# A change to a kernel

A Trainium2 kernel in Tile. Each change is traced through the code before it is run; then its result is given, and at the end why.

## The inputs

From the reference program:

~~~python
D_MODEL = 1024
BATCH = 1
SEQ = 256
DEPTH = 1
N_META = 16
CHUNK = 128
META_PAD = (-N_META) % CHUNK
RET_HEADS = 8
RET_DK = 64
RET_DV = 128
RET_QK_W = RET_HEADS * RET_DK
RET_V_W = RET_HEADS * RET_DV
MLA_HEADS = 8
MLA_Q_RANK = 384
MLA_KV_RANK = 256
MLA_NOPE = 64
MLA_ROPE = 32
MLA_DV = 64
MLA_QK = MLA_NOPE + MLA_ROPE
D_FF = ((-(-8 * D_MODEL // 3) + 255) // 256) * 256
ROPE_BASE = 10000.0
RMS_EPS = 1e-6
GN_EPS = 1e-5
SPLIT_SIZES = (RET_QK_W, RET_QK_W, RET_V_W, RET_V_W, MLA_Q_RANK, MLA_KV_RANK, MLA_ROPE, D_MODEL, D_MODEL)
SPLIT_IDX = tuple(int(s) for s in np.cumsum(SPLIT_SIZES)[:-1])
D_IN = int(sum(SPLIT_SIZES))
DEPTH_2 = 2
N_EVEN = (DEPTH_2 + 1) // 2
N_ODD = DEPTH_2 // 2
MIX_W = D_MODEL
A_WIDTH = MIX_W // 2
A_GROUPS = 8
A_GDIM = A_WIDTH // A_GROUPS
B_WIDTH = MIX_W // 2
B_HEADS = 8
B_HDIM = B_WIDTH // B_HEADS
QBLOCK = 128
C_HEADS = 4
C_V = MIX_W // C_HEADS
C_QK = C_V // 2
C_CHUNK = 128
CONV_W = 4
D_FF_2 = 4 * D_MODEL
EPS = 1e-6
def setup_inputs(seed=0):
    out = dict(first_inputs(seed))
    for name, value in second_inputs(seed + 1).items():
        if name != "x":
            out[name + "_2"] = value
    return out
def setup_inputs(seed=0):
    import zlib
    import numpy as np
    out = dict(_drawn_inputs(seed))
    spreads = {}
    factors = {'norm_mix_w': 2.985,
     'ret_gn_w': 6.405,
     'mla_q_norm_w': 8.0,
     'mla_kv_norm_w': 8.0,
     'norm_ffn_w': 3.245,
     'sg_ln_g_2': 3.972,
     'sg_ln_b_2': 8.0,
     'sb_q_norm_g_2': 5.48,
     'sb_k_norm_g_2': 5.459,
     'od_conv_b_2': 8.0,
     'od_i_b_2': 64.0,
     'od_out_norm_g_2': 3.643}
    for name, (base, spread) in spreads.items():
        noise = np.random.default_rng([zlib.crc32(name.encode()), seed]).standard_normal(out[name].shape)
        drawn = base * np.exp(spread * noise) if base else spread * noise
        out[name] = jnp.asarray(drawn.astype(out[name].dtype))
    for name, factor in factors.items():
        out[name] = (out[name] * factor).astype(out[name].dtype)
    return out
~~~

## The kernel

This version passes the check below. Parts that the changes do not touch are left out, as marked.

~~~python
import numpy as np
from contextlib import ExitStack
import concourse.bass as bass
import concourse.tile as tile
from concourse import mybir
F32 = mybir.dt.float32
F32R = mybir.dt.float32r
I32 = mybir.dt.int32
AF = mybir.ActivationFunctionType
ALU = mybir.AluOpType
AX = mybir.AxisListType
PSUM = bass.MemoryType.PSUM
D = 1024
T = 256
NM = 16
NA = T + NM
KT = [(0, 96), (96, 96), (192, 80)]
D_FF = 2816
BLK = 1024
SHIFT = 28
_S = np.cumsum([0, 512, 512, 1024, 1024, 384, 256, 32, 1024, 1024])
RQ, RK, RV, RG, CQ, CKV, KR, GRET, GMLA = [int(v) for v in _S[:-1]]
W_NAMES = ["w_in", "w_ret_out", "w_uq", "w_uk", "w_uv", "w_mla_out", "w_o", "w_ffn_gate", "w_ffn_up",
           "w_ffn_down", "ev_w_in_2", "ev_w_out_2", "mlp_w1_2", "mlp_w2_2", "od_w_in_2", "od_w_out_2"]
def _fm(name, layer, k0, nk, cols, group=2):
    out = []
    for g in range(0, len(cols), group):
        for kt in range(nk):
            for c in cols[g:g + group]:
                out.append((name, layer, k0 + kt * 128, c))
    return out
def _nat(name, layer, nk, c0, n):
    out = []
    for c in range(c0, c0 + n, 512):
        for kt in range(nk):
            out.append((name, layer, kt * 128, np.arange(c, c + 512)))
    return out
def _cols(c0, n):
    return [np.arange(c, c + 128) for c in range(c0, c0 + n, 128)]
def _uq_cols():
    nope = [np.concatenate([np.arange(h * 96, h * 96 + 64) for h in (2 * f, 2 * f + 1)]) for f in range(4)]
    rope = [np.concatenate([np.arange(h * 96 + 64, h * 96 + 96) for h in range(4 * f, 4 * f + 4)]) for f in range(2)]
    return nope + rope
def stream_plan():
    p = []
    p += _fm("w_in", 0, 0, 8, _cols(CKV, 256))
    p += [("w_in", 0, kt * 128, np.arange(KR, KR + 32)) for kt in range(8)]
    p += _fm("w_in", 0, 0, 8, _cols(CQ, 384), 3)
    p += _fm("w_in", 0, 0, 8, _cols(RK, 512), 1)
    p += _fm("w_in", 0, 0, 8, _cols(RQ, 512))
    p += _fm("w_in", 0, 0, 8, _cols(RV, 1024), 1)
    p += _fm("w_uk", 0, 0, 2, _cols(0, 512), 1)
    p += _nat("w_uv", 0, 2, 0, 512)
    p += _fm("w_uq", 0, 0, 3, _uq_cols())
    p += _nat("w_in", 0, 8, RG, 1024)
    p += _fm("w_in", 0, 0, 8, _cols(GRET, 1024))
    p += _fm("w_in", 0, 0, 8, _cols(GMLA, 1024))
    for g in range(4):
        p += _fm("w_ret_out", 0, 0, 8, _cols(g * 256, 256))
        p += _fm("w_mla_out", 0, 0, 4, _cols(g * 256, 256))
    p += _fm("w_o", 0, 0, 8, _cols(0, 1024))
    for f in range(22):
        for kt in range(8):
            for w in ("w_ffn_gate", "w_ffn_up"):
                p.append((w, 0, kt * 128, np.arange(f * 128, f * 128 + 128)))
    p += _fm("w_ffn_down", 0, 0, 22, _cols(0, 1024))
    p += _fm("ev_w_in_2", 0, 0, 8, _cols(1024, 512))
    p += _nat("ev_w_in_2", 0, 8, 512, 512)
    p += _fm("ev_w_in_2", 0, 0, 8, _cols(1536, 512))
    p += _fm("ev_w_in_2", 0, 0, 8, _cols(0, 512))
    p += _nat("ev_w_in_2", 0, 8, 2048, 512)
    p += _fm("ev_w_out_2", 0, 0, 4, _cols(0, 1024), 8)
    p += _fm("ev_w_out_2", 0, 512, 4, _cols(0, 1024))
    p += _fm("mlp_w1_2", 0, 0, 8, _cols(0, 4096))
    p += _fm("mlp_w2_2", 0, 0, 32, _cols(0, 1024))
    gates = np.full(64, -1)
    gates[0:4] = 3072 + np.arange(4)
    gates[32:36] = 3076 + np.arange(4)
    for h in range(4):
        p += _fm("od_w_in_2", 0, 0, 8, _cols(h * 128, 128) + _cols(512 + h * 128, 128))
        if h == 0:
            p += [("od_w_in_2", 0, kt * 128, gates) for kt in range(8)]
    p += _nat("od_w_in_2", 0, 8, 1024, 1024)
    p += _fm("od_w_in_2", 0, 0, 8, _cols(2048, 1024))
    p += _fm("od_w_out_2", 0, 0, 6, _cols(0, 1024), 8)
    p += _fm("od_w_out_2", 0, 768, 2, _cols(0, 1024))
    p += _fm("mlp_w1_2", 1, 0, 8, _cols(0, 4096))
    p += _fm("mlp_w2_2", 1, 0, 32, _cols(0, 768))
    p += _fm("mlp_w2_2", 1, 0, 32, _cols(768, 256), 1)
    return p
def place(plan):
    pos, offs = 0, []
    for _, _, _, cols in plan:
        w = len(cols)
        if pos // BLK != (pos + w - 1) // BLK:
            pos = (pos // BLK + 1) * BLK
        offs.append(pos)
        pos += w
    return offs, -(-pos // BLK)
PLAN = stream_plan()
OFFS, NBLK = place(PLAN)
def pack_weights(inp):
    out = np.zeros((128, NBLK * BLK), np.float32)
    for (name, layer, k0, cols), o in zip(PLAN, OFFS):
        w = inp[name][layer]
        if cols[0] >= 0 and cols[-1] - cols[0] == len(cols) - 1:
            out[:, o:o + len(cols)] = w[k0:k0 + 128, cols[0]:cols[-1] + 1]
        else:
            ok = np.nonzero(cols >= 0)[0]
            out[:, o + ok] = w[k0:k0 + 128, cols[ok]]
    return np.ascontiguousarray(out.reshape(128, NBLK, BLK).transpose(1, 0, 2))
VEC = [("g1", 8), ("gn", 8), ("qn", 3), ("kvn", 2), ("g2", 8), ("gf", 8), ("gm0", 8), ("gp0", 8), ("gm1", 8),
       ("gp1", 8), ("qg", 1), ("kg", 1), ("cw", 32), ("cb", 8), ("ib", 1), ("fb", 1), ("og", 8), ("df", 8), ("db", 8)]
# ... lines 114 to 117 left out
NVEC = _o
def _ft(v):
    return v.reshape(-1, 128).T
def pack_vec(i):
    rep = lambda v: np.broadcast_to(v[None], (128, v.shape[0]))
    d = {"g1": _ft(i["norm_mix_w"][0]), "gn": _ft(i["ret_gn_w"][0]), "qn": _ft(i["mla_q_norm_w"][0]),
         "kvn": _ft(i["mla_kv_norm_w"][0]), "g2": _ft(i["norm_ffn_w"][0]), "gf": _ft(i["norm_final_w"]),
         "gm0": _ft(i["mix_norm_g_2"][0]), "gp0": _ft(i["mlp_norm_g_2"][0]), "gm1": _ft(i["mix_norm_g_2"][1]),
         "gp1": _ft(i["mlp_norm_g_2"][1]), "qg": np.tile(i["sb_q_norm_g_2"][0], 2)[:, None],
         "kg": np.tile(i["sb_k_norm_g_2"][0], 2)[:, None],
         "cw": i["od_conv_w_2"][0].reshape(4, 8, 128).transpose(2, 1, 0).reshape(128, 32),
         "cb": _ft(i["od_conv_b_2"][0]), "ib": np.repeat(i["od_i_b_2"][0], 32)[:, None],
         "fb": np.repeat(i["od_f_b_2"][0], 32)[:, None], "og": _ft(i["od_out_norm_g_2"][0]),
         "df": rep(i["ret_decay_fwd"][0]), "db": rep(i["ret_decay_bwd"][0])}
    return np.ascontiguousarray(np.concatenate([d[n] for n, _ in VEC], 1))
def pack_even(i):
    w = i["sg_w_2"][0].transpose(2, 0, 1).reshape(128, 1024)
    b = np.repeat(i["sg_b_2"][0].reshape(4, 2, 1, 128), 64, 2).reshape(4, 128, 128).transpose(1, 0, 2).reshape(128, 512)
    g = np.broadcast_to(i["sg_ln_g_2"][0][None], (128, 512))
    c = np.broadcast_to(i["sg_ln_b_2"][0][None], (128, 512))
    return np.ascontiguousarray(np.concatenate([w, b, g, c], 1))
def constants():
    a = np.arange(128)
    k, m = a[:, None], a[None, :]
    eye = (k == m)
    rotm = np.zeros((128, 128))
# ... lines 144 to 147 left out
    tri01 = (k <= m)
    h4 = np.arange(4)[None, :]
    sel4 = (k == 32 * h4)
    spi = (k == h4)
# ... lines 152 to 162 left out
NCST = _o
def tables():
    pos = np.arange(NA, dtype=np.float32)
    def t(dim):
        half = dim // 2
        inv = (10000.0 ** (-np.arange(half) / half)).astype(np.float32)
        ang = (pos[:, None] * inv[None, :].astype(np.float32)).astype(np.float32)
        f = np.arange(128) % half
        return np.cos(ang).T[f], np.sin(ang).T[f]
# ... lines 172 to 176 left out
    rel = (q - 176 - p).astype(np.float32)
    return np.concatenate([cr, sr, cm, sm, np.maximum(rel, 0), np.maximum(-rel, 0)], 1).astype(np.float32)
class K:
    def __init__(s, ctx, tc, ap):
        s.tc, s.nc, s.ap = tc, tc.nc, ap
        E = ctx.enter_context
        s.p_const = E(tc.tile_pool(name="const", bufs=1))
        s.p_raw = E(tc.tile_pool(name="raw", bufs=5))
        s.p_hl = E(tc.tile_pool(name="hl", bufs=4))
        s.p_slot = E(tc.tile_pool(name="slot", bufs=1))
        s.p_wk = E(tc.tile_pool(name="wk", bufs=1))
        s.p_sm = E(tc.tile_pool(name="sm", bufs=4))
        s.ps_st = E(tc.tile_pool(name="psst", bufs=4, space=PSUM))
        s.ps_sd = E(tc.tile_pool(name="pssd", bufs=4, space=PSUM))
        s.cst = s.p_const.tile([128, 864], F32, name="cst")[:, :NCST]
        s.vec = s.p_const.tile([128, 192], F32, name="vec")[:, :NVEC]
        s.x = s.p_const.tile([128, 8, NA], F32, name="x")
        uv = lambda t: t[:, 12:12 + 2560].rearrange("p (k n) -> p k n", k=8)[:, :, :NA]
        s.uH = uv(s.p_const.tile([128, 2688], F32R, name="uH"))
        s.uL = uv(s.p_const.tile([128, 2688], F32R, name="uL"))
        s.si = 0
        s.blk = -1
        s.loaded = 0
        s.raws = []
        s.steps = []
        s.every = s.acc = 0.0
    def side(s, steps, every):
        s.steps += steps
        s.every = every
    def tick(s, n=1.0):
        s.acc += n
        while s.steps and s.acc >= s.every:
            s.acc -= s.every
            s.steps.pop(0)()
        if not s.steps:
            s.acc = 0.0
    def drain(s):
        while s.steps:
            s.steps.pop(0)()
    def c(s, n, a=0, b=None):
        o, w = COFF[n]
        return s.cst[:, o + a:o + (w if b is None else b)]
    def v(s, n, i=0, k=1):
        o, _ = VOFF[n]
        return s.vec[:, o + i:o + i + k]
    WK = {"e512": (512, 4), "w512": (544, 4), "w256": (272, 4), "ss": (512, 2), "sq": (544, 2), "rb": (256, 2), "rrb": (256, 1), "P": (288, 4), "cva": (256, 1), "cvb": (256, 1)}
    def wk(s, w=512, tag="w512"):
        z, bufs = s.WK[tag]
        return s.p_wk.tile([128, z], F32, tag=tag, name=tag, bufs=bufs)[:, :w]
    def slot(s, i, shape, dt=F32, off=None):
        if off is None:
            off = SHIFT if dt == F32R else 0
        n = 1
        for d in shape[1:]:
            n *= d
        t = s.p_slot.tile([shape[0], -(-(n + off) // 64) * 64], dt, tag=f"s{i}", name=f"s{i}")[:, off:off + n]
        names = "abcd"[:len(shape) - 1]
        if len(names) == 1:
            return t
        return t.rearrange(f"p ({' '.join(names)}) -> p {' '.join(names)}", **dict(zip(names, shape[1:])))
    def sm(s, w, tag="sm"):
        return s.p_sm.tile([128, w], F32, tag=tag, name=tag, bufs=2 if w >= 8 else 4)
    def pst(s):
        return s.ps_st.tile([128, 512], F32, tag="st", name="st")
    def psd(s):
        return s.ps_sd.tile([128, 512], F32, tag="sd", name="sd")
    def mm(s, out, l, r, start, stop):
        s.nc.tensor.matmul(out, lhsT=l, rhs=r, start=start, stop=stop, skip_group_check=True)
    def transpose(s, out, a, n=128):
        s.nc.tensor.transpose(out, a, s.c("eye", 0, n)[:n])
    def take(s, name, width):
        n, _, _, cols = PLAN[s.si]
        assert n == name and len(cols) == width, (n, name, len(cols), width)
        o = OFFS[s.si]
        s.si += 1
        nc = s.nc
        if o // BLK != s.blk:
            s.blk = o // BLK
            if s.blk >= s.loaded:
                s.load()
            raw = s.raws.pop(0)
            s.H = s.p_hl.tile([128, BLK], F32R, tag="H", name="H")
            s.L = s.p_hl.tile([128, BLK], F32R, tag="L", name="L")
            n = 512 if s.blk < 2 else BLK
            for c in range(0, BLK, n):
                s.h_copy = nc.scalar.copy(s.H[:, c:c + n], raw[:, c:c + n])
                nc.vector.tensor_sub(s.L[:, c:c + n], raw[:, c:c + n], s.H[:, c:c + n].bitcast(F32))
        q = o % BLK
        return s.H[:, q:q + width], s.L[:, q:q + width]
    def load(s, n=BLK):
        raw = s.p_raw.tile([128, BLK], F32, tag="raw", name="raw")
        for c in range(0, BLK, n):
            s.nc.sync.dma_start(out=raw[:, c:c + n], in_=s.ap["wpack"][s.loaded][:, c:c + n])
        s.raws.append(raw)
        s.loaded += 1
    def mm3(s, out, wh, wl, xh, xl, first, last):
        s.mm(out, wh, xh, first, False)
        s.mm(out, wh, xl, False, False)
        s.mm(out, wl, xh, False, last)
    def fm(s, names, nk, outs, H, L, width=128, starts=None, k0=0, last=True):
        for kt in range(k0, nk):
            for i, (n, o) in enumerate(zip(names, outs)):
                wh, wl = s.take(n, width)
                s.mm3(o, wh, wl, H(kt), L(kt), kt == 0 and (starts is None or starts[i]), last and kt == nk - 1)
                s.tick(width / 128.0)
    def fm2(s, name, nk, H, L, name2=None):
        p = s.pst().rearrange("p (f n) -> p f n", f=2)
        s.fm((name, name2 or name), nk, (p[:, 0], p[:, 1]), H, L, starts=(True, False))
        return p
    def nat(s, name, nk, H, L, rows, width=512):
        ps = [s.pst() for _ in rows]
        for kt in range(nk):
            wh, wl = s.take(name, width)
            for p, (t0, n) in zip(ps, rows):
                h, l = H(kt)[:, t0:t0 + n], L(kt)[:, t0:t0 + n]
                s.mm(p[:n], h, wh, kt == 0, False)
                s.mm(p[:n], l, wh, False, False)
                s.mm(p[:n], h, wl, False, kt == nk - 1)
            s.tick(2.0 * len(rows))
        return ps
    def split(s, hi, lo, src):
        s.nc.scalar.copy(hi, src)
        s.nc.vector.tensor_sub(lo, src, hi.bitcast(F32))
    def split_scaled(s, hi, lo, src, g):
        s.nc.scalar.activation(hi, src, AF.Copy, scale=g)
        s.nc.vector.scalar_tensor_tensor(lo, src, g, hi.bitcast(F32), ALU.mult, ALU.subtract)
    def rpow(s, out, ms, scale, eps, n):
        nc = s.nc
        t = s.sm(16, "rp")[:out.shape[0], :n]
        nc.vector.tensor_scalar(t, ms, scale, eps, ALU.mult, ALU.add)
        nc.gpsimd.tensor_tensor(out, t, s.c("mhalf", 0, n)[:out.shape[0]], ALU.pow)
    def u_tile(s, kt, g, m=NM):
        s.split_scaled(s.uH[:, kt, m:], s.uL[:, kt, m:], s.x[:, kt, m:], g)
    def stats(s, ss, k2, src=None):
        nc = s.nc
        xs = s.x[:, k2:k2 + 2, NM:] if src is None else src
        v = lambda t: t.rearrange("p (a n) -> p a n", a=2)[:, :, :T]
        if k2 == 0:
            nc.gpsimd.tensor_mul(ss, xs, xs)
        elif k2 < 6:
            q = v(s.wk(2 * NA, "sq"))
            nc.gpsimd.tensor_mul(q, xs, xs)
            nc.gpsimd.tensor_add(ss, ss, q)
            if k2 == 4:
                nc.gpsimd.tensor_add(ss[:, 0], ss[:, 0], ss[:, 1])
        else:
            q = v(s.wk(2 * NA, "sq"))
            nc.vector.tensor_mul(q, xs, xs)
            nc.vector.tensor_add(q[:, 0], q[:, 0], q[:, 1])
            nc.vector.tensor_add(ss[:, 0], ss[:, 0], q[:, 0])
    def colsum(s, parts, tiles):
        p = s.psd()
        for j, (t0, n) in enumerate(tiles):
            for a, z in enumerate(parts):
                s.mm(p[:n, j:j + 1], z[:, t0:t0 + n], s.c("one"), a == 0, a == len(parts) - 1)
        return p
    def bcast(s, out, cols, tiles, m=128):
        p = s.psd()
        for j, (t0, n) in enumerate(tiles):
            s.mm(p[:m, t0:t0 + n], cols[:n, j:j + 1].to_broadcast([n, m]), s.c("eye", 0, n)[:n], True, True)
        nt = tiles[-1][0] + tiles[-1][1]
        if out is None:
            return p[:m, :nt]
        s.nc.scalar.copy(out, p[:m, :nt])
    TT = [(0, 128), (128, 128)]
    def new_ss(s):
        return s.wk(2 * T, "ss").rearrange("p (a n) -> p a n", a=2)
    def rstd(s):
        r = s.sm(2, "rstd")
        rb = s.wk(T, "rb")
        ss = s.ss
        def a():
            p = s.colsum([ss[:, 0]], s.TT)
            s.rpow(r, p[:, 0:2], 1.0 / D, 1e-6, 2)
        s.side([a, lambda: s.bcast(rb, r, s.TT)], 4)
        return r, rb
    def U(s, m=NM):
        return (lambda kt: s.uH[:, kt, m:]), (lambda kt: s.uL[:, kt, m:])
    def b2(s, rb):
        n = rb.shape[1]
        return rb.rearrange("p (o n) -> p o n", o=1).to_broadcast([128, 2, n])
    def mixer1(s):
        nc, ap = s.nc, s.ap
        dma = nc.sync.dma_start
        one = s.sm(1, "warm")
        wz = s.wk(256, "w256")
        nc.vector.memset(wz, 0.0)
        pz = s.psd()
        wz = wz.bitcast(F32R)
        for i in range(WARM):
            s.mm(pz[:, 0:256], wz[:, 0:128], wz, True, True)
        nc.gpsimd.memset(one, 1.0)
        nc.scalar.activation(one, one, AF.Exp)
        tabs = s.slot(17, [128, 4 * NA])
        rel = s.slot(18, [128, 896])
        dma(out=s.x[:, 0:2], in_=ap["xT"][:, 0:2])
        dma(out=s.vec, in_=ap["vec"])
        s.load(512)
        dma(out=s.x[:, 2:4], in_=ap["xT"][:, 2:4])
        dma(out=s.x[:, 4:6], in_=ap["xT"][:, 4:6])
        s.load(512)
        dma(out=s.x[:, 6:8], in_=ap["xT"][:, 6:8])
        s.load()
        dma(out=s.cst, in_=ap["cst"])
        dma(out=tabs, in_=ap["tabs"][:, :4 * NA])
        s.load()
        dma(out=rel, in_=ap["tabs"][:, 4 * NA:])
        s.load()
        tab = [tabs[:, i * NA:(i + 1) * NA] for i in range(4)]
        relp, relm = rel[:, :448], rel[:, 448:]
        H, L = s.U(0)
        Ht, Lt = s.U()
        for kt in range(8):
            s.u_tile(kt, s.v("g1", kt), 0)
        ckvH = s.slot(0, [128, 2, NA], F32R)
        ckvL = s.slot(1, [128, 2, NA], F32R)
        ps = [s.pst()[:, :NA], s.pst()[:, :NA]]
        s.fm(("w_in",) * 2, 8, ps, H, L)
        sq = s.slot(5, [128, 2, NA])
        for f in range(2):
            s.split_scaled(ckvH[:, f], ckvL[:, f], ps[f], s.v("kvn", f))
            nc.scalar.activation(sq[:, f], ps[f], AF.Square)
        nc.gpsimd.tensor_add(sq[:, 0], sq[:, 0], sq[:, 1])
        pkr = s.pst()[:32, :NA]
        s.fm(("w_in",), 8, (pkr,), H, L, 32)
        sg, sv = s.slot(2, [128, 4, NA]), s.slot(7, [128, 2, NA])
        for k2 in (0, 2):
            nc.gpsimd.tensor_mul(sg[:, k2:k2 + 2], s.x[:, k2:k2 + 2], s.x[:, k2:k2 + 2])
        nc.gpsimd.tensor_add(sg[:, 0:2], sg[:, 0:2], sg[:, 2:4])
        with s.tc.issue_after(s.h_copy.ins):
            for q, k2 in ((sv, 4), (sg[:, 2:4], 6)):
                nc.scalar.activation(q, s.x[:, k2:k2 + 2], AF.Square)
        for q in (sg[:, 0:2], sg[:, 2:4]):
            nc.vector.tensor_add(sv, sv, q)
        nc.vector.tensor_add(sv[:, 0], sv[:, 0], sv[:, 1])
        akr = s.wk()[:32, :NA]
        nc.scalar.copy(akr, pkr)
        r96 = s.p_const.tile([128, 3], F32, name="r96")
        r128 = s.p_const.tile([128, 2], F32, name="r128")
        rb = s.p_const.tile([128, NA], F32, name="rb1")
        cosr = s.p_const.tile([128, NA], F32, name="cosr")
        sinr = s.p_const.tile([128, NA], F32, name="sinr")
        Km = [s.slot(3, [96, 4, NA]), s.slot(4, [96, 4, NA])]
        rk96 = s.p_const.tile([128, 3], F32, name="rk96")
        rkb = s.p_const.tile([128, NA], F32, name="rkb")
        def factors():
            p = s.colsum([sv[:, 0]], KT + [(NM, 128), (NM + 128, 128)])
            t96 = s.sm(4, "t96")
            nc.vector.memset(t96, 1.0)
            nc.vector.tensor_scalar(t96[:96, 0:2], p[:96, 0:2], 1.0 / D, 1e-6, ALU.mult, ALU.add)
            nc.vector.tensor_scalar(t96[:80, 2:3], p[:80, 2:3], 1.0 / D, 1e-6, ALU.mult, ALU.add)
            nc.gpsimd.tensor_tensor(r96, t96[:, 0:3], s.c("mhalf", 0, 3), ALU.pow)
            s.rpow(r128, p[:, 3:5], 1.0 / D, 1e-6, 2)
        def factors2():
            s.bcast(rb, r96, KT)
            nc.vector.tensor_mul(cosr, tab[0], rb)
            nc.vector.tensor_mul(sinr, tab[1], rb)
        def kv_factor():
            p = s.colsum([sq[:, 0]], KT)
            r2 = s.sm(3, "r2")
            nc.vector.tensor_mul(r2, r96, r96)
            t = s.sm(4, "t96")
            nc.vector.memset(t, 1.0)
            nc.vector.scalar_tensor_tensor(t[:96, 0:2], p[:96, 0:2], 1.0 / 256, r2[:96, 0:2], ALU.mult, ALU.mult)
            nc.vector.scalar_tensor_tensor(t[:80, 2:3], p[:80, 2:3], 1.0 / 256, r2[:80, 2:3], ALU.mult, ALU.mult)
            nc.vector.tensor_scalar_add(t[:, 0:3], t[:, 0:3], 1e-6)
            nc.gpsimd.tensor_tensor(t[:, 0:3], t[:, 0:3], s.c("mhalf", 0, 3), ALU.pow)
            nc.vector.tensor_mul(rk96, t[:, 0:3], r96)
        def kv_factor2():
            s.bcast(rkb, rk96, KT)
        def key_rope():
            p2 = s.psd()[:32, :NA]
            s.mm(p2, s.c("rotm", 0, 32)[:32], akr, True, True)
            t1 = s.wk()[:32, :NA]
            nc.vector.tensor_mul(t1, akr, tab[2][:32])
            t2 = s.wk()[:32, :NA]
            nc.vector.tensor_mul(t2, p2, tab[3][:32])
            nc.vector.tensor_add(t1, t1, t2)
            nc.vector.tensor_mul(Km[0][64:96, 0], t1, rb[:32])
            o3 = lambda z, n: z.rearrange("p (o n) -> p o n", o=1).to_broadcast([z.shape[0], n, z.shape[1]])
            nc.gpsimd.tensor_copy(Km[0][64:96, 1:4], o3(Km[0][64:96, 0], 3))
            nc.gpsimd.tensor_copy(Km[1][64:96, 0:4], o3(Km[0][64:96, 0], 4))
        s.side([factors, factors2, kv_factor, key_rope, kv_factor2], 6)
        cqH = s.slot(6, [128, 3, T], F32R)
        cqL = s.slot(16, [128, 3, T], F32R)
        pq = s.pst().rearrange("p (f n) -> p f n", f=2)
        pq2 = s.pst()[:, :T]
        s.fm(("w_in",) * 3, 8, (pq[:, 0], pq[:, 1], pq2), Ht, Lt, starts=(True, False, True))
        sqq = s.slot(15, [128, 3, T])
        for f, z in enumerate((pq[:, 0], pq[:, 1], pq2)):
            s.split_scaled(cqH[:, f], cqL[:, f], z, s.v("qn", f))
            nc.scalar.activation(sqq[:, f], z, AF.Square)
        nc.gpsimd.tensor_add(sqq[:, 0], sqq[:, 0], sqq[:, 1])
        nc.gpsimd.tensor_add(sqq[:, 0], sqq[:, 0], sqq[:, 2])
        qs = s.p_const.tile([128, 2], F32, name="qs")
        nqs = s.p_const.tile([128, 2], F32, name="nqs")
        def q_factor():
            p = s.colsum([sqq[:, 0]], s.TT)
            r2 = s.sm(2, "r2")
            nc.vector.tensor_mul(r2, r128, r128)
            t = s.sm(4, "t96")[:, 0:2]
            nc.vector.scalar_tensor_tensor(t, p[:, 0:2], 1.0 / 384, r2, ALU.mult, ALU.mult)
            nc.vector.tensor_scalar_add(t, t, 1e-6)
            nc.gpsimd.tensor_tensor(t, t, s.c("mhalf", 0, 2), ALU.pow)
            nc.vector.scalar_tensor_tensor(qs, t, 96.0 ** -0.5, r128, ALU.mult, ALU.mult)
            nc.vector.tensor_scalar_mul(nqs, qs, -1.0)
        s.side([q_factor], 6)
        rk = s.slot(7, [128, 4, NA])
        for f in range(4):
            p = s.pst()[:, :NA]
            s.fm(("w_in",), 8, (p,), H, L)
            sw = s.wk()[:, :NA]
            for b in range(0, 128, 32):
                nc.scalar.activation(sw[b ^ 32:(b ^ 32) + 32], p[b:b + 32], AF.Copy, scale=0.125)
            t1 = s.wk()[:, :NA]
            nc.vector.scalar_tensor_tensor(t1, p, 0.125, cosr, ALU.mult, ALU.mult)
# ... lines 493 to 495 left out
        ee = s.p_const.tile([128, 16], F32, name="ee")
        nc.scalar.activation(ee, s.v("df", 0, 16), AF.Exp)
        nc.gpsimd.tensor_scalar(ee, ee, -1.0, None, ALU.mult)
        Ems = {}
        def decay(g):
            Em = Ems[g] = s.slot(10 + g % 2, [128, 2, 448])
            for i in range(2):
                h = 2 * g + i
                w = s.wk(448, "sq")[:96]
                nc.scalar.activation(Em[:96, i], relp[:96], AF.Exp, scale=ee[:96, h:h + 1])
                nc.scalar.activation(w, relm[:96], AF.Exp, scale=ee[:96, 8 + h:9 + h])
                nc.gpsimd.tensor_mul(Em[:96, i], Em[:96, i], w)
        for g in range(2):
            ps = s.fm2("w_in", 8, Ht, Lt)
            sw = s.wk().rearrange("p (f n) -> p f n", f=2)
            for b in range(0, 128, 32):
                nc.scalar.copy(sw[b ^ 32:(b ^ 32) + 32], ps[b:b + 32])
            t1 = s.wk().rearrange("p (f n) -> p f n", f=2)
            nc.vector.tensor_mul(t1, ps, s.b2(cosr[:, NM:]))
# ... lines 515 to 518 left out
        comb = s.p_const.tile([128, 2, 8], F32, name="comb")
        Vcs, Ss = {}, {}
        def center(g, i, vt):
            def f():
                if i == 0:
                    Vcs[g] = s.slot(12 + g % 2, [96, 2, 3, 128])
                Vc = Vcs[g]
                pv = s.psd()[:96, :384].rearrange("p (j d) -> p j d", j=3)
                for j in range(3):
                    s.transpose(pv[:, j], vt[:, 96 * j:96 * j + 96])
                vm = s.sm(3, "vmean")[:96]
                nc.vector.tensor_reduce(vm, pv, AX.X, ALU.add)
                vm3 = vm.rearrange("p (j o) -> p j o", o=1).to_broadcast([96, 3, 128])
                nc.vector.scalar_tensor_tensor(Vc[:, i], vm3, -1.0 / 128, pv, ALU.mult, ALU.add)
            return f
        KSs, QSs = {}, {}
        def stack(g):
            def f():
                KS = KSs[g] = s.slot((2, 20)[g % 2], [128, 2, NA], F32R)
                QS = QSs[g] = s.slot((9, 5)[g % 2], [128, 2, 2, T], F32R)
                for e in range(2):
                    r, o = slice(64 * e, 64 * e + 64), slice(64 - 64 * e, 128 - 64 * e)
                    nc.scalar.copy(KS[r, e], rk[r, g])
                    nc.scalar.copy(QS[r, 0, e], rq[r, g])
                    nc.scalar.copy(QS[o, 0, e], rq[r, g])
                    nc.gpsimd.memset(QS[o, 1, e].bitcast(F32), 0.0)
                    nc.vector.tensor_sub(KS[o, e], rk[r, g], KS[r, e].bitcast(F32))
                    nc.vector.tensor_sub(QS[r, 1, e], rq[r, g], QS[r, 0, e].bitcast(F32))
            return f
        def scores(g, j):
            def f():
                t0, n = KT[j]
                p = s.psd()
                for e in range(2):
                    for a in range(2):
                        s.mm(p[:n, T * e:T * e + T], KSs[g][:, e, t0:t0 + n], QSs[g][:, a, e], e + a == 0, a == 1)
                o = 192 - 96 * j
                S = Ss[g, j] = s.wk(512, "e512").rearrange("p (h n) -> p h n", h=2)
                nc.vector.tensor_mul(S[:n], p[:n].rearrange("p (h n) -> p h n", h=2), Ems[g][:n, :, o:o + T])
            return f
# ... lines 559 to 599 left out
        ps = s.nat("w_uv", 2, cH, cL, KT)
# ... lines 601 to 608 left out
        ps = s.fm2("w_uq", 3, cH, cL)
        aq = s.wk().rearrange("p (f n) -> p f n", f=2)
        nc.scalar.copy(aq, ps)
        def q_rope():
            p2 = s.psd().rearrange("p (f n) -> p f n", f=2)
            for i in range(2):
                s.mm(p2[:, i], s.c("rotm"), aq[:, i], True, True)
            t2 = s.wk().rearrange("p (f n) -> p f n", f=2)
            nc.gpsimd.tensor_mul(aq, aq, s.b2(tab[2][:, NM:]))
            nc.vector.tensor_mul(t2, p2, s.b2(tab[3][:, NM:]))
            for f in range(2):
                for i in range(4):
                    r = slice(32 * i, 32 * i + 32)
                    nc.vector.tensor_add(Qm[f][64:96, i], aq[r, f], t2[r, f])
        mT = [s.slot(0, [128, 4, T], F32R), s.slot(1, [128, 4, T], F32R)]
        Ps, PTs = {}, {}
        def soft(h, q):
            def f():
                p = s.psd()[:, :NA]
                s.mm(p, Qm[h // 4][:, h % 4, q * 128:q * 128 + 128], Km[h // 4][:, h % 4], True, True)
                mx = s.sm(4, "mx")
                nc.vector.tensor_reduce(mx[:, 0:1], p, AX.X, ALU.max)
                nc.vector.tensor_mul(mx[:, 1:2], mx[:, 0:1], nqs[:, q:q + 1])
                P = Ps[h, q] = s.wk(288, "P")
                nc.gpsimd.memset(P[:, NA:], 0.0)
                nc.scalar.activation(P[:, :NA], p, AF.Exp, bias=mx[:, 1:2], scale=qs[:, q:q + 1], accum_out=mx[:, 2:3])
                nc.vector.reciprocal(mx[:, 3:4], mx[:, 2:3])
                nc.vector.tensor_scalar_mul(P[:, :NA], P[:, :NA], mx[:, 3:4])
            return f
        def trans(h, q):
            def f():
                if q == 0:
                    PTs[h] = s.slot((8, 9, 12)[h % 3], [96, 3, T])
                P, pt = Ps[h, q], PTs[h]
                pp = s.psd()[:96, :384].rearrange("p (j n) -> p j n", j=3)
                for j in range(3):
                    s.transpose(pp[:, j], P[:, 96 * j:96 * j + 96])
                nc.scalar.copy(pt[:, :, q * 128:q * 128 + 128], pp)
            return f
        def pv(hp):
            def f():
                po = s.psd()[:, :T]
                for j, (t0, n) in enumerate(KT):
                    for i in range(2):
                        h = 2 * hp + i
                        s.mm(po[64 * i:64 * i + 64], vm[j][:n, 64 * h:64 * h + 64], PTs[h][:n, j], j == 0, j == 2)
                s.split(mT[0][:, hp], mT[1][:, hp], po)
            return f
# ... lines 657 to 669 left out
        def gate_T(hg, i2):
            def f():
                p = s.psd().rearrange("p (h n) -> p h n", h=2)
                for i in range(2):
                    for q in range(2):
                        d = 2 * i2 + i
                        s.transpose(p[:, i, 128 * q:128 * q + 128], on[hg][:, q, 128 * d:128 * d + 128])
                for i in range(2):
                    d = 2 * i2 + i
                    s.split_scaled(yH[hg][:, d], yL[hg][:, d], p[:, i], s.v("gn", 4 * hg + d))
            return f
# ... lines 681 to 709 left out
        MH = [s.slot(8, [128, 4, T], F32R), s.slot(9, [128, 4, T], F32R)]
        ML = [s.slot(3, [128, 4, T], F32R), s.slot(4, [128, 4, T], F32R)]
# ... lines 712 to 723 left out
        s.residual("w_o", 8, M_h, M_l, 0.5, "g2")
    def residual(s, name, nk, H, L, scale, gain, final=False, ahead=0):
        nc = s.nc
        if gain:
# ... lines 728 to 755 left out
    def ffn1(s):
        nc = s.nc
        r, rb = s.rstd()
        H, L = s.U()
# ... lines 760 to 790 left out
        def a():
            p = s.colsum([s.ss[:, 0]], s.TT)
            s.rpow(rf, p[:, 0:2], 1.0 / D, 1e-6, 2)
            p = s.colsum([s.ss2[:, 0]], s.TT)
            nc.vector.tensor_mul(t, rf, rf)
            nc.vector.scalar_tensor_tensor(t, p[:, 0:2], 1.0 / D, t, ALU.mult, ALU.mult)
            nc.vector.tensor_scalar_add(t, t, 1e-6)
            nc.gpsimd.tensor_tensor(rr, t, s.c("mhalf", 0, 2), ALU.pow)
            nc.vector.tensor_mul(rr, rr, rf)
            nc.vector.tensor_mul(rr2, rr, rr)
        def b():
            s.bcast(rrb, rr, s.TT)
            s.bcast(rfb, rf, s.TT)
        def c():
            for g in range(4):
                xs = s.x[:, 2 * g:2 * g + 2, NM:]
                nc.gpsimd.tensor_mul(xs, xs, s.b2(rfb))
        return [a, b, c]
    def even(s):
# ... lines 810 to 816 left out
        H, L = s.U()
        rr = s.p_const.tile([128, 2], F32, name="rr")
        rrb = s.p_const.tile([128, T + 48], F32, name="rrb")[:, :T]
# ... lines 820 to 830 left out
        def head_sums(w):
            def f():
                pr = s.psd()
                for t in range(4):
                    s.mm(pr[32 * t:32 * t + 32, :T], s.c("selqk"), sqs[w][:, t], True, True)
                rows[w] = s.wk(T, "w256")
                nc.scalar.copy(rows[w], pr[:, :T])
            return f
# ... lines 839 to 872 left out
        def st_scores(hp):
            def f():
                fk = fac["k"]
                Z = Zs[hp] = s.slot(14 + hp, [128, 2, 384])
                S = Ss[hp] = s.slot((8, 6)[hp % 2], [128, 2, 384])
# ... lines 878 to 892 left out
        def st_suffix(hp):
            def f():
                Z, S = Zs[hp], Ss[hp]
                u0 = s.psd().rearrange("p (h n) -> p h n", h=2)
                s.mm(u0, s.c("negtri"), S[:, :, 0:256], True, False)
                s.mm(u0[:, :, 128:256], s.c("mone").to_broadcast([128, 128]), S[:, :, 256:384], False, True)
                u1 = s.psd()[:, :T].rearrange("p (h n) -> p h n", h=2)
                s.mm(u1, s.c("negtri"), S[:, :, 256:384], True, True)
                nc.vector.tensor_add(Z[:, :, 0:256], u0, Z[:, :, 0:256])
                nc.vector.tensor_add(Z[:, :, 256:384], u1, Z[:, :, 256:384])
                nc.scalar.activation(Z, Z, AF.Exp)
            return f
        def st_out(hp):
            def f():
                Z = Zs[hp]
                po = s.psd()[:, :T]
                for i in range(2):
                    h = 2 * hp + i
                    s.mm(po[64 * i:64 * i + 64], V[:, 0, 64 * h:64 * h + 64], Z[:, i, 0:256], True, False)
                for i in range(2):
                    h = 2 * hp + i
                    s.mm(po[64 * i:64 * i + 64, 128:256], V[:, 1, 64 * h:64 * h + 64], Z[:, i, 256:384], False, True)
                s.split(yH[1][:, hp], yL[1][:, hp], po)
            return f
        GC = 0.7978845608028654
        def gelu2(dst, z):
            w = s.wk(512, "w512")
            if len(z.shape) == 3:
                w = w.rearrange("p (f n) -> p f n", f=2)
            nc.scalar.activation(w, z, AF.Square)
            nc.vector.tensor_scalar(w, w, GC * 0.044715, GC, ALU.mult, ALU.add)
            nc.gpsimd.tensor_mul(w, w, z)
            nc.vector.tensor_scalar_max(w, w, -20.0)
            nc.scalar.activation(w, w, AF.Exp, scale=-2.0)
            nc.scalar.activation(w, w, AF.Ln, bias=s.c("one"))
            nc.scalar.activation(w, w, AF.Exp, scale=-1.0)
            nc.vector.scalar_tensor_tensor(dst, w, 2.0, z, ALU.mult, ALU.mult)
        def project(w, dst, gname):
            for g in range(2):
                ps = s.fm2("ev_w_in_2", 8, H, L)
                nc.scalar.activation(dst[:, 2 * g:2 * g + 2], ps, AF.Copy, scale=s.v(gname))
                nc.scalar.activation(sqs[w][:, 2 * g:2 * g + 2], ps, AF.Square)
# ... lines 935 to 956 left out
        ps = s.nat("ev_w_in_2", 8, H, L, s.TT)
# ... lines 958 to 979 left out
        V = s.slot(9, [128, 2, 512])
        s.steps[0:0] = [spatial(0), spatial(1)]
        s.side([st_suffix(3)], 6)
        ps = s.nat("ev_w_in_2", 8, H, L, s.TT)
# ... lines 984 to 986 left out
        s.side([st_out(i) for i in range(4)], 3)
# ... lines 988 to 990 left out
    def mlp(s, gain, final=False):
        nc = s.nc
        r, rb = s.rstd()
        H, L = s.U()
# ... lines 995 to 1004 left out
    def odd(s):
        nc = s.nc
        r, rb = s.rstd()
        H, L = s.U()
# ... lines 1009 to 1057 left out
        def gate_cols():
            pc = s.psd()
            for j in range(2):
                s.mm(pc[:, 4 * j:4 * j + 4], cc[:, 128 * j:128 * j + 128], s.c("sel4"), True, True)
                s.mm(pc[:, 8 + 4 * j:12 + 4 * j], em[:, 128 * j:128 * j + 128], s.c("sel4"), True, True)
            nc.vector.tensor_copy(ccol, pc[:, 0:16])
            s.split(Mr[:, 0], Mr[:, 1], M)
        def weights(h):
            def f():
                w = wt[h // 2][:, h % 2]
                pb = s.psd()[:, :T]
                for i in range(2):
                    s.mm(pb, sel4r[:, h:h + 1].to_broadcast([128, 128]), Mr[:, i], i == 0, i == 1)
                nc.vector.tensor_scalar(w[:, 0:256], pb, ccol[:, h:h + 1], 0.0, ALU.subtract, ALU.max)
                nc.vector.tensor_scalar(w[:, 256:384], pb[:, 128:256], ccol[:, 4 + h:5 + h], 0.0, ALU.subtract, ALU.max)
                nc.scalar.activation(w, w, AF.Exp, scale=-1.0)
                for o in (0, 256):
                    nc.gpsimd.tensor_mul(w[:, o:o + 128], w[:, o:o + 128], s.c("tri01"))
            return f
        SC = 0.25 * 128.0 ** -0.5
# ... lines 1078 to 1080 left out
            def f():
                w, S = wt[h // 2][:, h % 2], sw[h // 2][:, h % 2]
                if h == 0:
                    pd.append(s.psd().rearrange("p (f n) -> p f n", f=2))
                p = s.psd()[:, :384]
                s.mm(p[:, 0:256], qk[1][:, h, 0:128], qk[0][:, h], True, True)
                s.mm(p[:, 256:384], qk[1][:, h, 128:256], qk[0][:, h, 128:256], True, True)
                nc.vector.scalar_tensor_tensor(S, p, SC, w, ALU.mult, ALU.mult)
                o = slice(32 * h, 32 * h + 32)
                s.mm(pd[0][o, 0], ones32, S[:, 0:256], True, False)
                s.mm(pd[0][o, 0, 128:256], ones32, S[:, 256:384], False, True)
            return f
        sqs = {}
        def num(h):
            def f():
                S = sw[h // 2][:, h % 2]
                pn = s.psd().rearrange("p (f n) -> p f n", f=2)
                for i in range(2):
                    d = 256 * h + 128 * i
                    s.mm(pn[:, i], V[0][:, d:d + 128], S[:, 0:256], True, False)
                    s.mm(pn[:, i, 128:256], V[1][:, d:d + 128], S[:, 256:384], False, True)
                sq = sqs[h] = s.wk(512).rearrange("p (f n) -> p f n", f=2)
                nc.scalar.activation(sq, pn, AF.Square)
                for i in range(2):
                    f = 2 * h + i
                    nc.scalar.activation(nm[f // 4][:, f % 4], pn[:, i], AF.Copy, scale=s.v("og", f))
            return f
        def num_ms(h):
            def f():
                o = slice(32 * h, 32 * h + 32)
                for i in range(2):
                    s.mm(pd[0][o, 1], ones32, sqs[h][:, i], i == 0, i == 1)
            return f
        rows = []
        def factor_rows():
            rows.append(s.wk(512))
            nc.scalar.activation(rows[0][:, 0:T], pd[0][:, 0], AF.Abs)
            nc.scalar.copy(rows[0][:, T:], pd[0][:, 1])
        def factor():
            pt = s.psd()
            for i in range(4):
                s.transpose(pt[:, 128 * i:128 * i + 128], rows[0][:, 128 * i:128 * i + 128])
            den, ms = [pt[:, 256 * i:256 * i + 256].rearrange("p (c r) -> p c r", r=32)[:, :, 0] for i in range(2)]
            nc.vector.scalar_tensor_tensor(fcol, den, 1e17, ccol[:, 8:16], ALU.min, ALU.max)
            nc.vector.tensor_mul(fcol, fcol, fcol)
            nc.vector.scalar_tensor_tensor(fcol, fcol, 256e-6, ms, ALU.mult, ALU.add)
            nc.gpsimd.tensor_tensor(fcol, fcol, s.c("mhalf", 0, 8), ALU.pow)
        def gated(h):
            def f():
                k = 2 * (h % 2)
                z = og[h // 2][:, k:k + 2]
                pb = s.psd()[:, :T]
                for j in range(2):
                    s.mm(pb[:, 128 * j:128 * j + 128], fcol[:, 4 * j + h:4 * j + h + 1].to_broadcast([128, 128]), s.c("eye"),
                         True, True)
                nc.vector.scalar_tensor_tensor(z, z, 8.0, s.b2(pb), ALU.mult, ALU.mult)
                s.split(yH[h // 2][:, k:k + 2], yL[h // 2][:, k:k + 2], z)
            return f
        qk_head(0)
        p = s.pst()[:64, :T]
        s.fm(("od_w_in_2",), 8, (p,), H, L, 64)
        nc.vector.tensor_mul(gs[0:64, 0], p, rb[:64])
        s.side([gate_chain, gate_cols] + [weights(h) for h in range(4)] + [scores(0)], 5)
        for h in range(1, 4):
            qk_head(h)
            s.steps.append(scores(h))
        V = [s.slot(6, [128, 1024]), s.slot(7, [128, 1024])]
        for cch in range(2):
# ... lines 1149 to 1152 left out
            if cch == 0:
                s.side([num(0), num(1), num_ms(0), num_ms(1)], 4)
        s.side([num(2), num(3), num_ms(2), num_ms(3), factor_rows, factor], 2)
        yH = [s.slot(12, [128, 4, T], F32R), s.slot(13, [128, 4, T], F32R)]
        yL = [s.slot(14, [128, 4, T], F32R), s.slot(15, [128, 4, T], F32R)]
# ... lines 1158 to 1166 left out
        s.drain()
        y_h = lambda kt: yH[kt // 4][:, kt % 4]
        y_l = lambda kt: yL[kt // 4][:, kt % 4]
        s.residual("od_w_out_2", 8, y_h, y_l, 1.0, "gp1", ahead=6)
    def newton_rsqrt(s, parts, scale=1.0):
        nc = s.nc
        for y, v, t in parts:
            nc.vector.tensor_scalar(y.bitcast(I32), v.bitcast(I32), -0.5, 1597463007.0, ALU.mult, ALU.add)
        for i in range(3):
            c = scale if i == 2 else 1.0
            for y, v, t in parts:
                nc.vector.tensor_mul(t, y, y)
            for y, v, t in parts:
                nc.vector.scalar_tensor_tensor(t, t, -0.5 * c, v, ALU.mult, ALU.mult)
            for y, v, t in parts:
                nc.vector.scalar_tensor_tensor(y, t, 1.5 * c, y, ALU.add, ALU.mult)
WARM = 19
def body(ctx, tc, ap):
    k = K(ctx, tc, ap)
    k.mixer1()
    k.drain()
    k.ffn1()
    k.even()
    k.mlp("gm1")
    k.odd()
    k.mlp(None, True)
    assert k.si == len(PLAN)
def host_arrays(inputs):
    i = {n: np.asarray(a) for n, a in inputs.items()}
    h = np.concatenate([i["meta_tokens"], i["x"][0]], 0)
    for n in W_NAMES:
        assert i[n].dtype == np.float32
    return {"xT": np.ascontiguousarray(h.T.reshape(8, 128, NA).transpose(1, 0, 2)), "vec": pack_vec(i), "cst": constants(),
            "tabs": tables(), "even": pack_even(i), "wpack": pack_weights(i)}
def kernel(**inputs):
    import concourse.bacc as _bacc
    from concourse.bass_utils import run_bass_kernel_spmd as _run
    nc = _bacc.Bacc("TRN2", target_bir_lowering=False, num_devices=1, dynamic_dma_scratch_size=4096)
    arrays, ap = {}, {}
    for n, a in host_arrays(inputs).items():
        arrays["in_" + n] = a
        ap[n] = nc.dram_tensor("in_" + n, a.shape, F32, kind="ExternalInput").ap()
    ap["yT"] = nc.dram_tensor("out_yT", (128, 8, T), F32, kind="ExternalOutput").ap()
    with tile.TileContext(nc, schedule_with_timeline_sim=True) as tc, ExitStack() as ctx:
        body(ctx, tc, ap)
    r = _run(nc, [arrays], core_ids=[0])
    y = r.results[0]["out_yT"]
    return np.ascontiguousarray(y.transpose(1, 0, 2).reshape(D, T).T)[None]
~~~

## The check

Each version is built for the chip and then run in the instruction-level simulator with its race detector on. The run must end, and the outputs must be finite and agree with the reference within bounds. A version can fail by a data race, a semaphore race, a deadlock, NaN or inf, wrong values, a read of memory that it has not written, or a refusal by the build. The simulator fills memory that was never written with NaN and refuses most reads of bytes that still belong to an earlier tile. Tile gives a tile its slot at its first write; tiles of one tag take their slots in the order in which the code first writes them, while other ready work may be reordered; a deadlock over slots is found when the kernel is built.

## Change 1, to the kernel above

~~~diff
--- before.py
+++ after.py
@@ -43,9 +43,8 @@
     return nope + rope
 def stream_plan():
     p = []
-    p += _fm("w_in", 0, 0, 8, _cols(CKV, 256))
+    p += _fm("w_in", 0, 0, 8, _cols(CKV, 256) + _cols(CQ, 384), 5)
     p += [("w_in", 0, kt * 128, np.arange(KR, KR + 32)) for kt in range(8)]
-    p += _fm("w_in", 0, 0, 8, _cols(CQ, 384), 3)
     p += _fm("w_in", 0, 0, 8, _cols(RK, 512), 1)
     p += _fm("w_in", 0, 0, 8, _cols(RQ, 512))
     p += _fm("w_in", 0, 0, 8, _cols(RV, 1024), 1)
@@ -97,6 +96,7 @@
         offs.append(pos)
         pos += w
     return offs, -(-pos // BLK)
+FIRST = {0: [(0, 384), (384, 1024)], 1: [(0, 512), (512, 1024)]}
 PLAN = stream_plan()
 OFFS, NBLK = place(PLAN)
 def pack_weights(inp):
@@ -257,16 +257,16 @@
             raw = s.raws.pop(0)
             s.H = s.p_hl.tile([128, BLK], F32R, tag="H", name="H")
             s.L = s.p_hl.tile([128, BLK], F32R, tag="L", name="L")
-            n = 512 if s.blk < 2 else BLK
-            for c in range(0, BLK, n):
-                s.h_copy = nc.scalar.copy(s.H[:, c:c + n], raw[:, c:c + n])
-                nc.vector.tensor_sub(s.L[:, c:c + n], raw[:, c:c + n], s.H[:, c:c + n].bitcast(F32))
+            for a, b in FIRST.get(s.blk, [(0, BLK)]):
+                nc.scalar.copy(s.H[:, a:b], raw[:, a:b])
+                nc.vector.tensor_sub(s.L[:, a:b], raw[:, a:b], s.H[:, a:b].bitcast(F32))
         q = o % BLK
         return s.H[:, q:q + width], s.L[:, q:q + width]
-    def load(s, n=BLK):
+    def load(s, queues=None):
         raw = s.p_raw.tile([128, BLK], F32, tag="raw", name="raw")
-        for c in range(0, BLK, n):
-            s.nc.sync.dma_start(out=raw[:, c:c + n], in_=s.ap["wpack"][s.loaded][:, c:c + n])
+        cuts = FIRST[s.loaded] if queues else [(0, BLK)]
+        for (a, b), q in zip(cuts, queues or [s.nc.sync]):
+            q.dma_start(out=raw[:, a:b], in_=s.ap["wpack"][s.loaded][:, a:b])
         s.raws.append(raw)
         s.loaded += 1
     def mm3(s, out, wh, wl, xh, xl, first, last):
@@ -365,23 +365,22 @@
         wz = wz.bitcast(F32R)
         for i in range(WARM):
             s.mm(pz[:, 0:256], wz[:, 0:128], wz, True, True)
+        tabs = s.slot(17, [128, 4 * NA])
+        rel = s.slot(18, [128, 896])
+        xt = lambda a, b: dma(out=s.x[:, a:b], in_=ap["xT"][:, a:b])
+        xt(0, 1)
+        dma(out=s.vec, in_=ap["vec"])
+        s.load((nc.scalar, nc.sync))
         nc.gpsimd.memset(one, 1.0)
         nc.scalar.activation(one, one, AF.Exp)
-        tabs = s.slot(17, [128, 4 * NA])
-        rel = s.slot(18, [128, 896])
-        dma(out=s.x[:, 0:2], in_=ap["xT"][:, 0:2])
-        dma(out=s.vec, in_=ap["vec"])
-        s.load(512)
-        dma(out=s.x[:, 2:4], in_=ap["xT"][:, 2:4])
-        dma(out=s.x[:, 4:6], in_=ap["xT"][:, 4:6])
-        s.load(512)
-        dma(out=s.x[:, 6:8], in_=ap["xT"][:, 6:8])
+        for k in range(1, 7, 2):
+            xt(k, k + 2)
+            s.load()
+        xt(7, 8)
+        dma(out=s.cst, in_=ap["cst"])
         s.load()
-        dma(out=s.cst, in_=ap["cst"])
         dma(out=tabs, in_=ap["tabs"][:, :4 * NA])
-        s.load()
         dma(out=rel, in_=ap["tabs"][:, 4 * NA:])
-        s.load()
         tab = [tabs[:, i * NA:(i + 1) * NA] for i in range(4)]
         relp, relm = rel[:, :448], rel[:, 448:]
         H, L = s.U(0)
@@ -390,23 +389,33 @@
             s.u_tile(kt, s.v("g1", kt), 0)
         ckvH = s.slot(0, [128, 2, NA], F32R)
         ckvL = s.slot(1, [128, 2, NA], F32R)
+        cqH = s.slot(6, [128, 3, T], F32R)
+        cqL = s.slot(16, [128, 3, T], F32R)
         ps = [s.pst()[:, :NA], s.pst()[:, :NA]]
-        s.fm(("w_in",) * 2, 8, ps, H, L)
+        pq = s.pst().rearrange("p (f n) -> p f n", f=2)
+        zq = [pq[:, 0], pq[:, 1], s.pst()[:, :T]]
+        for kt in range(8):
+            for o, u in [(o, (H, L)) for o in ps] + [(o, (Ht, Lt)) for o in zq]:
+                wh, wl = s.take("w_in", 128)
+                s.mm3(o, wh, wl, u[0](kt), u[1](kt), kt == 0 and o is not zq[1], kt == 7)
         sq = s.slot(5, [128, 2, NA])
         for f in range(2):
             s.split_scaled(ckvH[:, f], ckvL[:, f], ps[f], s.v("kvn", f))
             nc.scalar.activation(sq[:, f], ps[f], AF.Square)
+        sqq = s.slot(15, [128, 3, T])
+        for f, z in enumerate(zq):
+            s.split_scaled(cqH[:, f], cqL[:, f], z, s.v("qn", f))
+            nc.scalar.activation(sqq[:, f], z, AF.Square)
         nc.gpsimd.tensor_add(sq[:, 0], sq[:, 0], sq[:, 1])
-        pkr = s.pst()[:32, :NA]
+        nc.gpsimd.tensor_add(sqq[:, 0], sqq[:, 0], sqq[:, 1])
+        nc.gpsimd.tensor_add(sqq[:, 0], sqq[:, 0], sqq[:, 2])
+        pkr = s.psd()[:32, :NA]
         s.fm(("w_in",), 8, (pkr,), H, L, 32)
-        sg, sv = s.slot(2, [128, 4, NA]), s.slot(7, [128, 2, NA])
-        for k2 in (0, 2):
-            nc.gpsimd.tensor_mul(sg[:, k2:k2 + 2], s.x[:, k2:k2 + 2], s.x[:, k2:k2 + 2])
-        nc.gpsimd.tensor_add(sg[:, 0:2], sg[:, 0:2], sg[:, 2:4])
-        with s.tc.issue_after(s.h_copy.ins):
-            for q, k2 in ((sv, 4), (sg[:, 2:4], 6)):
-                nc.scalar.activation(q, s.x[:, k2:k2 + 2], AF.Square)
-        for q in (sg[:, 0:2], sg[:, 2:4]):
+        sg, sv = s.slot(2, [128, 6, NA]), s.slot(7, [128, 2, NA])
+        qs = [sv] + [sg[:, k:k + 2] for k in (0, 2, 4)]
+        for k2, q in zip((0, 2, 4, 6), qs):
+            nc.scalar.activation(q, s.x[:, k2:k2 + 2], AF.Square)
+        for q in qs[1:]:
             nc.vector.tensor_add(sv, sv, q)
         nc.vector.tensor_add(sv[:, 0], sv[:, 0], sv[:, 1])
         akr = s.wk()[:32, :NA]
@@ -456,18 +465,6 @@
             o3 = lambda z, n: z.rearrange("p (o n) -> p o n", o=1).to_broadcast([z.shape[0], n, z.shape[1]])
             nc.gpsimd.tensor_copy(Km[0][64:96, 1:4], o3(Km[0][64:96, 0], 3))
             nc.gpsimd.tensor_copy(Km[1][64:96, 0:4], o3(Km[0][64:96, 0], 4))
-        s.side([factors, factors2, kv_factor, key_rope, kv_factor2], 6)
-        cqH = s.slot(6, [128, 3, T], F32R)
-        cqL = s.slot(16, [128, 3, T], F32R)
-        pq = s.pst().rearrange("p (f n) -> p f n", f=2)
-        pq2 = s.pst()[:, :T]
-        s.fm(("w_in",) * 3, 8, (pq[:, 0], pq[:, 1], pq2), Ht, Lt, starts=(True, False, True))
-        sqq = s.slot(15, [128, 3, T])
-        for f, z in enumerate((pq[:, 0], pq[:, 1], pq2)):
-            s.split_scaled(cqH[:, f], cqL[:, f], z, s.v("qn", f))
-            nc.scalar.activation(sqq[:, f], z, AF.Square)
-        nc.gpsimd.tensor_add(sqq[:, 0], sqq[:, 0], sqq[:, 1])
-        nc.gpsimd.tensor_add(sqq[:, 0], sqq[:, 0], sqq[:, 2])
         qs = s.p_const.tile([128, 2], F32, name="qs")
         nqs = s.p_const.tile([128, 2], F32, name="nqs")
         def q_factor():
@@ -480,7 +477,7 @@
             nc.gpsimd.tensor_tensor(t, t, s.c("mhalf", 0, 2), ALU.pow)
             nc.vector.scalar_tensor_tensor(qs, t, 96.0 ** -0.5, r128, ALU.mult, ALU.mult)
             nc.vector.tensor_scalar_mul(nqs, qs, -1.0)
-        s.side([q_factor], 6)
+        s.side([factors, factors2, kv_factor, key_rope, kv_factor2, q_factor], 4)
         rk = s.slot(7, [128, 4, NA])
         for f in range(4):
             p = s.pst()[:, :NA]
@@ -1180,7 +1177,7 @@
                 nc.vector.scalar_tensor_tensor(t, t, -0.5 * c, v, ALU.mult, ALU.mult)
             for y, v, t in parts:
                 nc.vector.scalar_tensor_tensor(y, t, 1.5 * c, y, ALU.add, ALU.mult)
-WARM = 19
+WARM = 14
 def body(ctx, tc, ap):
     k = K(ctx, tc, ap)
     k.mixer1()
~~~

### Trace

1. Hunks in order.
 - `stream_plan`: CKV (2 column blocks) and CQ (3) become one group of 5; the 32-wide KR tiles follow.
 - `FIRST`: cut points for blocks 0 and 1.
 - `take`: H/L conversion by those cuts; `s.h_copy` goes.
 - `load`: optional queue tuple, tag `raw`.
 - Start of `mixer1`: `xT` DMAs cut 1, 2, 2, 2, 1; block 0 is split over the scalar and sync queues; `cst` moves earlier.
 - Projections: four `st` banks open together; slots 6, 16, 15 are written earlier; `pkr` moves to tag `sd`; `sg` in slot 2 grows to [128, 6, NA]; all squares go to ScalarE; `issue_after` goes.
 - Side steps: the cq block is removed, and six steps are queued at interval 4 before the rk loop.
 - `WARM` 19 to 14.

2. Does the packed stream still match the order of `take`? `_fm` with group 5 yields, for each kt, CKV0, CKV1, CQ0, CQ1, CQ2. The new loop takes five 128-wide `w_in` tiles per kt in the order ps0, ps1, zq0, zq1, zq2. kt=0 covers offsets 0 to 640, kt=4 covers 2560 to 3200, kt=7 covers 4480 to 5120. KR starts at 5120, which is block 5 column 0, and ends at 5376. Formerly the section ran 2048 + 256 + 3072 = 5376, so every later offset is unchanged. No tile straddles 1024, because 128 divides it. Host packing and device reads share `PLAN`, so the order agrees.

3. Are all bytes of a block loaded and converted before use? `s.load((nc.scalar, nc.sync))` runs with `loaded` = 0: cuts (0,384) and (384,1024) pair with two queues and cover 1024 columns. The loop k = 1, 3, 5 loads blocks 1, 2, 3 whole, and a fifth `s.load()` loads block 4. That is five tiles in five `raw` buffers, so no upfront load waits for a buffer. Block 5 is loaded by `if s.blk >= s.loaded`, after block 0's raw has readers that need nothing later. Conversion of block 1 uses (0,512),(512,1024), again complete. A DMA from the scalar queue is legal: the Trainium skill's DMA page places plain copies on SP or ACT. Tile supplies the waits per written region.

4. Is every part of `s.x` written? `xt(0,1)`, then (1,3), (3,5), (5,7), then (7,8): eight tiles, each once. `u_tile(kt)` reads tile kt, and the squares read pairs such as 0:2 that span two DMAs; Tile tracks both writers. `vec` is issued before its `g1` reads, and `cst`, `tabs` and `rel` before theirs.

5. PSUM groups. Banks: ps0, ps1, `pq`, and `zq[2]`, exactly the four `st` buffers. Can zq0's start destroy zq1? At kt=0, zq0's first matmul has start=True and clears the bank's bits; `o is not zq[1]` is false for zq1, since the loop yields the same list object, so zq1 starts with False onto clear bits and overwrites. The Trainium skill's PSUM page gives this idiom for disjoint columns of one bank. For kt=1 to 7 no start occurs, so interleaving harms neither partial sum. zq2 and both ps have their own banks and starts. All groups stop at kt=7. `pkr` cannot take a fifth `st` bank first, and it does not: it uses `sd`, where the only earlier tile is `pz`.

6. Release of those banks: the rk loop's first `pst()` needs ps0's readers, `split_scaled` and the Square, which need only `vec` and the matmuls. No side step lies on that path, so no cycle forms.

7. Sum of squares. `qs` lists sv and three pairs of sg, filled from x pairs 0, 2, 4, 6; three adds and `sv[:,0]+sv[:,1]` give all eight tiles. ScalarE writes fp32 SBUF from SBUF, which is legal. The name `qs` is later rebound to the constant tile before any closure that reads it runs: `q_factor` and `soft` see the tile. Removing `issue_after` removes only an ordering preference; the data dependencies remain. Whether a left-out line reads `s.h_copy` cannot be seen.

8. Are `cosr` and `sinr` written before the rk loop reads them? The KR ticks of 0.25 each find no steps, and `if not s.steps: s.acc = 0.0` resets the count. f=0 gives eight ticks of 1: tick 4 runs `factors`, tick 8 runs `factors2`, still inside `fm`. `t1 = ... cosr` comes after `fm` returns. It is just in time. f=1: ticks 12 and 16 run `kv_factor`, `key_rope`; f=2: ticks 20 and 24 run `kv_factor2`, `q_factor`. `rkb` and `qs` therefore exist before the rk loop ends at tick 32.

9. Slot 7: `rk = s.slot(7, ...)` is now called while sv still awaits its read in `factors`. Does rk overwrite it? The slot is given at rk's first write, and the first rk result needs `cosr`, hence follows `factors`' matmul at tick 4. sv's reads precede that write in code, and they do not depend on rk. Closed by `factors` at tick 4.

10. Tag `w512`, four buffers: `akr` now lives through f=0 until `key_rope` at tick 16. f=0 takes sw and t1 (lines 493 to 495 are left out and may take one more). `key_rope` then needs t1 and t2. The f=0 tiles are released by the f=0 arithmetic, which waits only for `factors2`, so a free slot comes without akr's release; `akr`'s two readers precede t2's write. No cycle is visible.

11. Slots 5 and 15 (`sq`, `sqq`) are held until ticks 12 and 24. The visible next tenant of slot 5 is `QS` in `stack`, which reads rq and is therefore later. Slots 6 and 16 have no earlier tenant in print.

12. Space: slot 2 needs 1632 padded to 1664 columns. Against the former 1088 this adds at most 576 × 4 = 2304 bytes per partition. The other tenants are in left-out lines, so a total cannot be formed; the printed pools are large, so a refusal for space stays possible but unsupported.

13. `WARM` 14 only shortens a run into `pz`, which nobody reads.

14. Weighing: no certain fault appears. The riskiest new access is the read of `cosr` at f=0, closed by `factors2` running at tick 8 of that same `fm`; next is sv under slot 7, closed by `factors` at tick 4. The remaining doubt is slot 2's growth. The forecast is that the version passes.

Verdict before the run: it passes the check (chance of passing: 75 in 100).

### Result

The version passed the check.

## Why change 1 passed

A near version read memory that it had not written, or went out of bounds:

~~~text
RuntimeError: Attempt to read data for sbuf tensor cosr_360 (id: 45) accessed memory that's uninitialized
~~~

From that version to this one:

~~~diff
--- before.py
+++ after.py
@@ -478,5 +478,5 @@
             nc.vector.scalar_tensor_tensor(qs, t, 96.0 ** -0.5, r128, ALU.mult, ALU.mult)
             nc.vector.tensor_scalar_mul(nqs, qs, -1.0)
-        s.side([factors, factors2, kv_factor, key_rope, kv_factor2, q_factor], 6)
+        s.side([factors, factors2, kv_factor, key_rope, kv_factor2, q_factor], 4)
         rk = s.slot(7, [128, 4, NA])
         for f in range(4):
~~~

The weakest place is the first rk trip, `f = 0`: after `s.fm(("w_in",), 8, (p,), H, L)` it reads `cosr`, which only the side step `factors2` writes. Side steps run when `s.acc >= s.every`, one tick per 128-wide tile. The KR ticks before `s.side` leave no credit, because `if not s.steps: s.acc = 0.0`. So `f = 0` has exactly eight ticks. At interval 4, `factors` runs at tick 4 and `factors2` at tick 8, inside `fm`, ahead of `t1 = ... cosr` in code order.

The near version differs only in the interval. At 6, `factors` runs at tick 6 and `factors2` at tick 12, in `f = 1`, after the read for `f = 0` is already in the code. Its message names `cosr_360` as uninitialized, which is that read.

The deciding rule is that Tile can order a read only behind writes already traced, and for the side steps the tick count sets the tracing order. In the kernel before the change, interval 6 was safe because the separate cq `fm` gave 3 × 8 = 24 ticks between `s.side` and the rk loop. The new cq loop calls `take` and `mm3` without `tick` and stands before `s.side`, so that supply is gone. A run on the chip: not run.

The trace in hindsight. The forecast was right. Step 8 decided it: ticks 4 and 8 run `factors` and `factors2` before `f = 0` reads `cosr`; recounted, all six steps fall at 4, 8, 12, 16, 20 and 24.

Step 1 is false at "`cst` moves earlier": it was issued after three weight-block loads and is now issued after four (blocks 0 to 3).

The pass settles, for the checker, the doubts left open: a left-out reader of `s.h_copy` (step 7), the `w512` buffers across unprinted lines (step 10), and space for slot 2, whose growth is at most 1664 − 1088 = 576 columns, 2304 bytes (step 12). Steps 10 and 12 rested partly on left-out lines. Step 12 is too wide at "The other tenants" being in left-out lines: `KS` in `stack` is a printed tenant of slot 2, but its 576 padded columns do not change the bound.

To carry over. When work that advanced a tick counter is moved ahead of the queued side steps, or loses its tick, recount the ticks up to the first consumer of each step's output. The producing step must be traced before that read.
